# A change to a kernel

A Trainium2 kernel in raw Bass. Each change is traced through the code before it is run; then its result is given, and at the end why.

## The inputs

From the reference program:

~~~python
D_MODEL = 1024
BATCH = 1
SEQ = 256
DEPTH = 2
CHUNK = 64
N_MIXERS = 2
N_LAYERS_A = (DEPTH + 1) // 2
N_LAYERS_B = DEPTH // 2
SGU_BLOCK = 128
SGU_WIDTH = 2 * D_MODEL
SGU_GROUPS = 16
SGU_GROUP_DIM = SGU_WIDTH // SGU_GROUPS
RWKV_HEAD_DIM = 64
RWKV_HEADS = D_MODEL // RWKV_HEAD_DIM
DECAY_LORA = 64
AAA_LORA = 64
MV_LORA = 32
GATE_LORA = 128
FFN_HIDDEN = 4 * D_MODEL
RMS_EPS = 1e-6
LN_EPS = 1e-5
GN_EPS = 64e-5
DEPTH_2 = 1
ATTN_HEADS = 8
HEAD_DIM = 64
ATTN_WIDTH = ATTN_HEADS * HEAD_DIM
Q_BLOCK = 128
POOL_WINDOWS = (2, 4, 8, 16)
POOL_GROUPS = len(POOL_WINDOWS)
POOL_WIDTH = D_MODEL - ATTN_WIDTH
POOL_GROUP_DIM = POOL_WIDTH // POOL_GROUPS
IN_WIDTH = 3 * ATTN_WIDTH + ATTN_HEADS + POOL_WIDTH
N_EXPERT_GROUPS = 4
EXPERTS_PER_GROUP = 8
TOP_K_EXPERT = 2
D_EXPERT = 256
N_MOD = 6
EPS = 1e-6
NEG_INF = -1e30
FGATE_BIAS_INIT = 3.0
_drawn_inputs = setup_inputs
def setup_inputs(seed=0):
    out = dict(first_inputs(seed))
    for name, value in second_inputs(seed + 1).items():
        if name != "x":
            out[name + "_2"] = value
    return out
def setup_inputs(seed=0):
    import zlib
    import numpy as np
    out = dict(_drawn_inputs(seed))
    spreads = {}
    factors = {'sgu_b_in': 4.034,
     'sgu_ln_g': 3.485,
     'sgu_ln_b': 6.029,
     'rwkv_w_lora_a': 8.0,
     'rwkv_w_lora_b': 8.0,
     'rwkv_a0': 3.892,
     'rwkv_k_k': 4.035,
     'rwkv_k_a': 3.482,
     'rwkv_ln_g': 4.721,
     'rwkv_ln_b': 7.67,
     'norm_mix_g_2': 8.0,
     'norm_ffn_g_2': 4.723,
     'norm_final_g_2': 8.534,
     'b_fgate_2': 37.508,
     'pool_scale_2': 2.828,
     'b_router_group_2': 8.0,
     'b_router_expert_2': 8.0}
    for name, (base, spread) in spreads.items():
        noise = np.random.default_rng([zlib.crc32(name.encode()), seed]).standard_normal(out[name].shape)
        drawn = base * np.exp(spread * noise) if base else spread * noise
        out[name] = __import__('jax').numpy.asarray(drawn.astype(out[name].dtype))
    for name, factor in factors.items():
        out[name] = (out[name] * factor).astype(out[name].dtype)
    return out
~~~

## The kernel

This version passes the check below. Parts that the changes do not touch are left out, as marked.

~~~python
from contextlib import ExitStack
import numpy as np
import concourse.bass as bass
from concourse import mybir
F32 = mybir.dt.float32
F32R = mybir.dt.float32r
ALU = mybir.AluOpType
ACT = mybir.ActivationFunctionType
AX = mybir.AxisListType
P = 128
SEQ, D = 256, 1024
TT = SEQ // P
# ... lines 13 to 110 left out
def build(nc, a, out):
    with ExitStack() as ctx:
        sems = {}
        def sem(name):
            if name not in sems:
                sems[name] = ctx.enter_context(nc.semaphore(name))
            return sems[name]
# ... lines 118 to 246 left out
        picked = [tiles(slot(4 + b)) for b in range(2)]
# ... lines 248 to 257 left out
        ps = ctx.enter_context(nc.psum_tensor("ps", [P, 8, 512], F32))
# ... lines 259 to 264 left out
        def part(b):
# ... lines 266 to 278 left out
        def _(sp):
# ... lines 280 to 351 left out
            with sp.Fori(0, EXPERTS // 4 - 1) as i:
                for pr in range(2):
                    pair_loads([i * 4 + (4 + 2 * pr + s_) for s_ in range(2)], 2 * pr,
                               i * 2 + (pr + 1), i * 2 + (pr + 1))
# ... lines 356 to 380 left out
        def _(act):
# ... lines 382 to 538 left out
                                       ACT.Copy).then_inc(sem("y_state"), 1)
                act.wait_ge(sem("y_mm"), 2 * NCH)
                act.dma_start(r_lnrow[:, 0, :], a["rwkv_ln_g"].to_broadcast([P, D])).then_inc(sem("ln_in"), 16)
                act.dma_start(r_lnrow[:, 1, :], a["rwkv_ln_b"].to_broadcast([P, D])).then_inc(sem("ln_in"), 16)
                act.dma_start(r_gb, a["rwkv_g_lora_b"][0]).then_inc(sem("gb_in"), 16)
                act.wait_ge(sem("to_root"), 2)
                act.activation(gst[:, 32:64], gst[:, 32:64], ACT.Sqrt).then_inc(sem("root"), 1)
                for c in range(4):
                    hi(FIRST["rwkv_o"] + c + AHEAD)
            ffn(0, FIRST["ffn0"])
            def gates_and_mixer():
                act.wait_ge(sem("ada_used"), 27)
                act.dma_start(gates[:, 0, :], a["b_ada_2"][:, 2 * D:3 * D].to_broadcast([P, D])
                              ).then_inc(sem("gate_in"), 16)
                act.dma_start(gates[:, 1, :], a["b_ada_2"][:, 5 * D:6 * D].to_broadcast([P, D])
                              ).then_inc(sem("gate_in"), 16)
                for t in range(TT):
                    act.wait_ge(x_part, 4 * 3 + 2 * t + 2)
                    act.activation(tiles(slot(4), 2)[:, t, :], Xv[:, t, :], ACT.Square, scale=D ** -0.5,
                                   accum_out=ss_first[:, t:t + 1]).then_inc(sem("norm_ss"), 1)
                    act.wait_ge(sem("norm_ss"), TT * nth("f") + t - 1)
                    act.activation(std_first[:, t:t + 1], ss_first[:, t:t + 1], ACT.Sqrt, bias=eps
                                   ).then_inc(sem("norm_std"), 1)
                for t in range(TT):
                    act.wait_ge(sem("scaled_x"), t + 1)
                    act.activation(tiles(slot(4), 2)[:, t, :], scaled_x[:, t, :], ACT.Square, scale=D ** -0.5,
                                   accum_out=ss[:, t:t + 1]).then_inc(sem("norm_ss"), 1)
                    act.wait_ge(sem("norm_ss"), TT * nth(4) + t - 1)
                    act.wait_ge(sem("eps_first"), t + 1)
                    act.activation(std[:, t:t + 1], ss[:, t:t + 1], ACT.Sqrt, bias=eps_first[:, t:t + 1]
                                   ).then_inc(sem("norm_std"), 1)
                act.wait_ge(sem("modcol"), 1)
                gains(4, HhT, lambda j: gain2[:, j:j + 1], lambda j: modcol[:, j:j + 1])
                act.wait_ge(sem("gate_mm"), 9)
                act.dma_start(slot(7), a["pool_matrices"]).then_inc(sem("pool_in"), 16)
                for c in range(8):
                    act.wait_ge(used, FIRST["in2"] + c + 1)
                    if c < 4:
                        act.activation((qT if c < 2 else kT)[:, 2 * (c % 2):2 * (c % 2) + 2, :],
                                       ps[:, 4 + c, :].rearrange("p (f n) -> p f n", f=2), ACT.Copy,
                                       scale=HD ** -0.5 if c < 2 else 1.0).then_inc(sem("in2_copied"), 1)
                    elif c % 2:
                        for t in range(TT):
                            act.activation((vtm if c < 6 else utm)[:, t, :], ps[:, c - 1 + t, :], ACT.Copy
                                           ).then_inc(sem("in2_copied"), 1)
                    hi(FIRST["in2"] + c + AHEAD)
                    if c == 3:
                        fl = f_tmp[:, 16:32].rearrange("p (t n) -> p t n", t=TT)
                        act.wait_ge(sem("f_negabs"), 1)
                        act.activation(fl, fl, ACT.Exp).then_inc(sem("f_ln"), 1)
                        act.wait_ge(sem("f_ln"), 1)
                        act.activation(fl, fl, ACT.Ln, bias=1.0).then_inc(sem("f_ln"), 1)
                for h in range(AH):
                    st = att_stat[:, h % 2, :]
                    act.wait_ge(sem("att_max"), h + 1)
                    p_ = prob[:, h % 2, :]
                    act.activation(p_[:, 0:P], p_[:, 0:P], ACT.Exp, bias=st[:, 0:1], accum_out=st[:, 2:3])
                    act.activation(p_[:, P:3 * P], p_[:, P:3 * P], ACT.Exp, bias=st[:, 1:2],
                                   accum_out=st[:, 3:4]).then_inc(sem("att_exp"), 1)
                for c in range(4):
                    hi(FIRST["out2"] + c + AHEAD)
            def moe():
                act.dma_start(iota, a["iota"]).then_inc(sem("iota_in"), 16)
                squares(5, 5)
                gains(5, r_h, lambda j: gain2[:, 8 + j:9 + j], lambda j: modcol[:, 24 + j:25 + j])
                act.wait_ge(sem("norm_xn"), TT * 6)
                for t in range(TT):
                    act.activation(tiles(XhT[:, t, :]), by_rows(t), ACT.Copy, scale=rstd[:, t:t + 1]
                                   ).then_inc(sem("x_hi"), 1)
                act.dma_start(finrow, a["norm_final_g_2"].unsqueeze(0).to_broadcast([P, D])
                              ).then_inc(sem("fin_in"), 16)
                act.wait_ge(sem("ro_logits"), 1)
                act.activation(ro[:, 72:80], ro[:, 72:80], ACT.Exp).then_inc(sem("ro_exp"), 1)
                act.wait_ge(sem("ro_logits"), 2)
                act.activation(ro[:, 200:202], ro[:, 200:202], ACT.Exp).then_inc(sem("ro_exp"), 1)
                def copy_picked(buf, part, bank):
                    for f in range(2):
                        k = 2 * part + f
                        ins = act.activation(picked[buf][:, k, :], ps[:, bank, QUAD * f:QUAD * (f + 1)],
                                             ACT.Identity, scale=gain2[:, 8 + k:9 + k], bias=modcol[:, 24 + k:25 + k])
                    ins.then_inc(sem("picked"), 1)
                for part in range(4):
                    act.wait_ge(sem("gather_mm"), part + 1)
                    copy_picked(0, part, 4 + part)
                def two_quads(i):
                    for q in range(2):
                        for pr in range(2):
                            m = 2 * q + pr
                            act.wait_ge(sem("gate_up_mm"), i * 4 + (m + 1))
                            act.activation(e_silu, ps[:, 6, 0:DE].rearrange("p (f k) -> p k f", k=2), ACT.Silu
                                           ).then_inc(sem("e_silu"), 1)
                            act.wait_ge(sem("gather_mm"), i * 8 + (4 * q + 2 * pr + 5))
                            copy_picked(1 - q, 2 * pr, 7)
                            act.wait_ge(sem("scatter_copied"), i * 2 + (q + 1))
                            act.wait_ge(sem("down_mm"), i * 4 + (m + 1))
                            for half in range(2):
                                ins = act.activation(Yh[:, 512 * half:512 * (half + 1)], ps[:, 4 + half, :], ACT.Copy,
                                                     scale=wslot[:, q, pr:pr + 1])
                            ins.then_inc(sem("Y_hi"), 1)
                            act.wait_ge(sem("gather_mm"), i * 8 + (4 * q + 2 * pr + 6))
                            copy_picked(1 - q, 2 * pr + 1, 7)
                with act.Fori(0, EXPERTS // 8) as i:
                    two_quads(i)
                act.wait_ge(sem("moe_index"), 1)
                more = act.value_load(moe_index[0:1, EXTRA:EXTRA + 1], min_val=0, max_val=EXTRA)
                with act.If(more > 0):
                    with act.Fori(EXPERTS // 8, (EXPERTS + EXTRA) // 8) as i:
                        two_quads(i)
                squares("g", 6)
            rwkv()
            ffn(1, FIRST["ffn1"])
            gates_and_mixer()
            moe()
        @block.vector
        def _(dve):
            chained = [0]
            chain = sem("dve_chain")
            def do(ins):
                chained[0] += 1
                ins.then_inc(chain, 1)
            def settle():
                dve.wait_ge(chain, chained[0])
            def scales(m):
                for t in range(TT):
                    dve.wait_ge(sem("norm_std"), TT * nth(m) + t - 1)
                    do(dve.reciprocal(rstd[:, t:t + 1], std[:, t:t + 1]))
                    settle()
                    dve.tensor_scalar(tiles(diag[:, :], TT)[:, t, :], ident, rstd[:, t:t + 1], None, ALU.mult
                                      ).then_inc(sem("norm_xn"), 1)
            def lows(m, gain):
                for j in range(KT):
                    dve.wait_ge(sem("norm_hi"), 4 * m + j // 2 + 1)
                    dve.scalar_tensor_tensor(HlT[:, j, :], ps[:, 4 + j // 2, 256 * (j % 2):256 * (j % 2 + 1)], gain(j),
                                             HhT[:, j, :].bitcast(F32), ALU.mult, ALU.subtract
                                             ).then_inc(sem("norm_h"), 1)
            def add_to_x(name, last):
                before = ACC_BEFORE[name] + (21 if name in ("ffn0", "ffn1") else 0)
                for b in range(4):
                    if b < 3:
                        dve.wait_ge(acc_done, before + b + 1)
                    else:
                        dve.wait_ge(used, last)
                    dve.tensor_tensor(part(b), ps[:, b, :], part(b), ALU.add).then_inc(x_part, 1)
            do(dve.memset(eps, EPS))
            dve.memset(zeros, 0.0).then_inc(sem("zeros"), 1)
            dve.wait_ge(sem("ident_in"), 16)
            scales(0)
            dve.wait_ge(hi_done, 1)
            dve.tensor_tensor(wlo[0][:, :], raw[0][:, :], whi[0][:, :].bitcast(F32), ALU.subtract).then_inc(lo_done, 1)
            dve.wait_ge(sem("col_in"), 16)
            lows(0, lambda j: colv("norm_mix0", j))
            v = slot(5, 2).rearrange("p (t d) -> p t d", t=TT)
            bin_row = slot(7)
            dve.wait_ge(sem("bin_in"), 16)
            for c in range(4):
                dve.wait_ge(used, FIRST["sgu_v"] + 2 * c + 2)
                for t in range(TT):
                    ins = dve.tensor_tensor(v[:, t, 512 * c:512 * (c + 1)], ps[:, 2 * (c % 2) + t, :],
                                            bin_row[:, 512 * c:512 * (c + 1)], ALU.add)
                ins.then_inc(sem("v_biased"), 1)
            wsT = slot(10)
            dve.wait_ge(sem("gating_in"), 32)
            dve.memset(tiles(wsT, SG)[CH:P, :, 0:CH], 0.0).then_inc(sem("ws_masked"), 1)
            dve.wait_ge(sem("v_gelu"), 4)
            for t in range(TT):
                for q in range(4):
                    do(dve.bn_stats(bns[:, (4 * t + q) * 6:(4 * t + q + 1) * 6], v[:, t, 512 * q:512 * (q + 1)]))
# ... lines 706 to 1011 left out
            def gated_add(m, done, before, last):
                tmp = tiles(slot(7 if m else 4), 4)
                for b in range(4):
# ... lines 1015 to 1021 left out
                    dve.tensor_tensor(part(b), part(b), tmp[:, b, :], ALU.add).then_inc(x_part, 1)
# ... lines 1023 to 1122 left out
            def moe():
# ... lines 1124 to 1249 left out
                def two_quads(i):
                    for q in range(2):
                        for pr in range(2):
                            m = 2 * q + pr
                            if pr == 0:
# ... lines 1255 to 1272 left out
                            if pr == 0:
# ... lines 1274 to 1281 left out
                            for half in range(2):
                                h = slice(512 * half, 512 * (half + 1))
                                ins = dve.scalar_tensor_tensor(Yl[:, h], ps[:, 4 + half, :], wslot[:, q, pr:pr + 1],
# ... lines 1285 to 1317 left out
        def _(pe):
# ... lines 1319 to 1672 left out
                    if h >= 2:
                        pe.wait_ge(sem("att_max"), h - 1)
                    for o, t, s_ in ((slice(0, P), 0, P), (slice(P, 3 * P), 1, SEQ)):
                        tok = slice(P * t, P * (t + 1))
                        pe.matmul(ps[:, h % 2, o], qT[f, j, tok], kT[f, j, 0:s_], start=True, stop=True)
                    for o, t, s_ in ((slice(0, P), 0, P), (slice(P, 3 * P), 1, SEQ)):
                        tok = slice(P * t, P * (t + 1))
                        ins = pe.matmul(ps[:, 2 + h % 2, o], f_a[:, tok], f_bh[:, h, 0:s_], start=True, stop=True)
                    ins.then_inc(sem("score_mm"), 1)
                pe.wait_ge(sem("pool_done"), PG)
                scores(0)
                scores(1)
                for h in range(AH):
                    pe.wait_ge(sem("prob"), h + 1)
                    if h >= 2:
                        pe.wait_ge(sem("probT"), h - 1)
                    for b in range(3):
                        ins = pe.transpose(ps[:, 4 + h % 2, P * b:P * (b + 1)], prob[:, h % 2, P * b:P * (b + 1)], ident)
                    ins.then_inc(sem("probT_mm"), 1)
                    if h + 2 < AH:
                        scores(h + 2)
                    pe.wait_ge(sem("probT"), h + 1)
                    j, f = h // 2, slice(HD * (h % 2), HD * (h % 2 + 1))
                    if j >= 2:
                        pe.wait_ge(sem("att_done"), j - 1)
                    V = [vtm[:, t, HD * h:HD * (h + 1)] for t in range(TT)]
                    o, pT = ps[f, 6 + j % 2, 0:SEQ], probT[:, h % 2, :]
                    pe.matmul(o[:, 0:P], V[0], pT[:, 0:P], start=True, stop=True)
                    pe.matmul(o[:, P:SEQ], V[0], pT[:, P:2 * P], start=True, stop=False)
                    pe.matmul(o[:, P:SEQ], V[1], pT[:, 2 * P:3 * P], start=False, stop=True).then_inc(sem("av_mm"), 1)
                for c in range(4):
                    n = have(FIRST["out2"] + c)
                    if c < 2:
                        pe.wait_ge(sem("att_done"), 4)
                    accumulate(n, C2hT[:, 2 * c:2 * c + 2, :], C2lT[:, 2 * c:2 * c + 2, :], c == 0, c == 3, c == 3)
            def moe():
                norm(5)
                pe.wait_ge(sem("norm_hi"), 4 * 6)
                for t in range(TT):
                    for k in range(KT):
                        ins = pe.matmul(ps[:, 6, NR * t:NR * (t + 1)], r_h[:, k, P * t:P * (t + 1)], w_r[:, k, :],
                                        start=k == 0, stop=k == KT - 1)
                ins.then_inc(sem("ro_mm"), 1)
                pe.wait_ge(sem("chosen"), 1)
                chosen = ro[:, 384:448].rearrange("p (t e) -> p t e", t=TT)
                for t in range(TT):
                    for s_ in range(TT):
                        pe.matmul(ps[:, 7, EXPERTS * t:EXPERTS * (t + 1)], cum[:, s_, P * t:P * (t + 1)],
                                  chosen[:, s_, :], start=s_ == 0, stop=s_ == TT - 1)
                for s_ in range(TT):
                    ins = pe.matmul(ps[:, 7, 64:64 + EXPERTS], cc("ones"), chosen[:, s_, :],
                                    start=s_ == 0, stop=s_ == TT - 1)
                ins.then_inc(sem("position_mm"), 1)
                def gather(buf, part, bank):
                    for f in range(2):
                        k = 2 * part + f
                        n = 0
                        for x in (XhT, XlT):
                            for t in range(TT):
                                ins = pe.matmul(ps[:, bank, QUAD * f:QUAD * (f + 1)], x[:, t, P * k:P * (k + 1)],
                                                GrT[buf][:, t, :], start=n == 0, stop=n == 3)
                                n += 1
                    ins.then_inc(sem("gather_mm"), 1)
                def scatter_transposes(buf, bank):
                    for pair in range(2):
                        for t in range(TT):
                            ins = pe.transpose(ps[:, bank, SEQ * pair + P * t:SEQ * pair + P * (t + 1)],
                                               tiles(Gw[buf], TT)[:, t, P * pair:P * (pair + 1)], ident)
                    ins.then_inc(sem("scatter_tp"), 1)
                def scatter_add(buf, pair, finish=False):
                    for t in range(TT):
                        w = scatter[buf][:, SEQ * pair + P * t:SEQ * pair + P * (t + 1)]
                        for half in range(2):
                            h = slice(512 * half, 512 * (half + 1))
                            pe.matmul(ps[:, 2 * t + half, :], w, Yh[:, h], start=False, stop=False,
                                      skip_group_check=True)
                            pe.matmul(ps[:, 2 * t + half, :], w, Yl[:, h], start=False, stop=False,
                                      skip_group_check=True)
                            if finish:
                                pe.matmul(ps[:, 2 * t + half, :], zeros, zero_cols, start=False, stop=True,
                                          skip_group_check=True).then_inc(sem("moe_done"), 1)
                pe.wait_ge(sem("one_hot"), 1)
                for part in range(4):
                    gather(0, part, 4 + part)
                for b in range(4):
                    pe.matmul(ps[:, b, :], zeros, zero_cols, start=True, stop=False, skip_group_check=True)
                def two_quads(i):
# ... lines 1760 to 1770 stand in the diff
                                        ins = pe.matmul(ps[CAP * s_:CAP * (s_ + 1), 6, DE * j:DE * (j + 1)],
                                                        picked[q][:, k, at:at + CAP], w[:, k, :],
                                                        start=k == 0, stop=k == KT - 1)
                            ins.then_inc(sem("gate_up_mm"), 1)
                            if pr == 0:
                                scatter_transposes(q, 7)
                            else:
                                pe.wait_ge(sem("scatter_copied"), i * 2 + (q + 1))
                            pe.wait_ge(sem("Y_lo"), i * 4 + (m + 1))
                            scatter_add(1 - q if pr == 0 else q, 1 - pr)
                            pe.wait_ge(sem("e_hid"), i * 4 + (m + 1))
                            for k in range(2):
                                ins = pe.transpose(ps[:, 6, P * k:P * (k + 1)], e_hid[:, k, :], ident)
                            ins.then_inc(sem("hidT_mm"), 1)
                            if pr == 0:
                                pe.wait_ge(sem("one_hot"), i * 2 + (q + 2))
                                pe.wait_ge(sem("scatter_copied"), i * 2 + (q + 1))
                            else:
                                pe.wait_ge(sem("picked"), i * 8 + (4 * q + 6))
                            gather(1 - q, 2 * pr, 7)
                            pe.wait_ge(sem("e_hidT"), i * 4 + (m + 1))
                            pe.wait_ge(sem(f"w_in{pr}2"), i * 64 + 32 * (q + 1))
                            for half in range(2):
                                for k in range(2):
                                    for s_ in range(2):
                                        w = w_e[2 * pr + s_][2][:, :].rearrange("p (k n) -> p k n", k=2)
                                        ins = pe.matmul(ps[CAP * s_:CAP * (s_ + 1), 4 + half, :],
                                                        e_hidT[:, k, CAP * s_:CAP * (s_ + 1)],
                                                        w[:, k, 512 * half:512 * (half + 1)], start=k == 0, stop=k == 1)
                            ins.then_inc(sem("down_mm"), 1)
                            pe.wait_ge(sem("picked"), i * 8 + (4 * q + 2 * pr + 5))
                            gather(1 - q, 2 * pr + 1, 7)
                with pe.Fori(0, EXPERTS // 8) as i:
                    two_quads(i)
                pe.wait_ge(sem("Y_lo"), EXPERTS // 2 + 1)
                pe.wait_ge(sem("moe_index"), 1)
                more = pe.value_load(moe_index[0:1, EXTRA:EXTRA + 1], min_val=0, max_val=EXTRA)
                with pe.If(more > 0):
                    with pe.Fori(EXPERTS // 8, (EXPERTS + EXTRA) // 8) as i:
                        two_quads(i)
                    pe.wait_ge(sem("Y_lo"), (EXPERTS + EXTRA) // 2 + 1)
                scatter_add(1, 1, True)
            ffn(0, FIRST["ffn0"])
            rwkv()
            ffn(1, FIRST["ffn1"])
            mixer2()
            moe()
def kernel(**inputs):
    import concourse.bacc as bacc
    from concourse.bass_utils import run_bass_kernel_spmd
    def columns(v):
        return np.asarray(v, np.float32).reshape(-1, P).T
    def interleaved(v):
        return np.asarray(v, np.float32).reshape(-1, P, KT).transpose(1, 0, 2).reshape(P, -1)
    g = {k: np.asarray(v) for k, v in inputs.items()}
    parts = {"norm_mix0": g["norm_mix_g"][0], "norm_mix1": g["norm_mix_g"][1],
             "norm_ffn0": g["norm_ffn_g"][0], "norm_ffn1": g["norm_ffn_g"][1],
             "b_in_u": g["sgu_b_in"][0, :SGU], "sgu_ln_g": g["sgu_ln_g"], "sgu_ln_b": g["sgu_ln_b"],
             "mu": g["rwkv_mu"], "w0": g["rwkv_w0"], "a0": g["rwkv_a0"], "k_k": g["rwkv_k_k"],
             "k_a": g["rwkv_k_a"], "r_k": g["rwkv_r_k"], "norm_mix2": g["norm_mix_g_2"],
             "norm_ffn2": g["norm_ffn_g_2"], "pool_scale": g["pool_scale_2"], "c": g["c_2"], "b_ada": g["b_ada_2"]}
    arrays = {name: np.ascontiguousarray(g[name]) for name in DIRECT}
    placed = {name: columns(v) for name, v in parts.items()}
    placed["norm_ffn2"] = interleaved(parts["norm_ffn2"])
    b_ada = parts["b_ada"].reshape(NMOD, D)
    placed["b_ada"] = np.concatenate([columns(b_ada[:3]), interleaved(b_ada[3:])], 1)
    arrays["cols"] = np.ascontiguousarray(np.concatenate([placed[name] for name, _ in COLS], 1))
    arrays["consts"] = shape_constants()
    arrays["iota"] = np.ascontiguousarray(np.broadcast_to(np.arange(QUAD, dtype=np.float32), (P, QUAD)))
    arrays["head_rows"] = head_rows()
    arrays["attention_consts"] = attention_constants()
    arrays["pool_matrices"] = pool_matrices().reshape(P, TT * PG * SEQ)
    def rows(w):
        return w.reshape(KT, P, -1).transpose(1, 0, 2)
    router = np.concatenate([g["w_router_group_2"][0], *g["w_router_expert_2"][0]], 1)
    arrays["w_small"] = np.ascontiguousarray(np.concatenate(
        [rows(g["w_in_2"][0][:, 3 * AW:3 * AW + AH]).reshape(P, -1), router.reshape(P, -1),
         g["w_pool_2"][0].transpose(1, 0, 2).reshape(P, -1)], 1))
    arrays["b_small"] = np.concatenate([g["b_fgate_2"].reshape(1, -1), g["b_router_group_2"].reshape(1, -1),
                                        g["b_router_expert_2"].reshape(1, -1)], 1)
# ... lines 1851 to 1858 left out
~~~

## The check

Each version is built for the chip and then run in the instruction-level simulator with its race detector on. The run must end, and the outputs must be finite and agree with the reference within bounds. A version can fail by a data race, a semaphore race, a deadlock, NaN or inf, wrong values, a read of memory that it has not written, or a refusal by the build. The simulator fills memory that was never written with NaN and refuses most reads of bytes that still belong to an earlier tile.

## Change 1, to the kernel above

~~~diff
--- before.py
+++ after.py
@@ -1760,11 +1760,11 @@
                     for q in range(2):
                         for pr in range(2):
                             m = 2 * q + pr
-                            if pr == 0:
-                                pe.wait_ge(sem("picked"), i * 8 + (4 * q + 4))
                             for j in range(2):
                                 pe.wait_ge(sem(f"w_in{pr}{j}"), i * 64 + 32 * (q + 1))
                                 for k in range(KT):
+                                    if pr == 0 and j == 0 and k % 2 == 0:
+                                        pe.wait_ge(sem("picked"), i * 8 + (4 * q + k // 2 + 1))
                                     for s_ in range(2):
                                         w = w_e[2 * pr + s_][j][:, :].rearrange("p (k n) -> p k n", k=KT)
                                         at = P * pr + CAP * s_
~~~

### Trace

1. Hunk by hunk. One hunk, inside the tensor engine's `two_quads`. It removes `pe.wait_ge(sem("picked"), i * 8 + (4 * q + 4))`, which stood ahead of all gate/up matmuls of a `pr == 0` pair. It adds, for `pr == 0`, `j == 0` and even `k`, a wait on `picked` for `i * 8 + (4 * q + k // 2 + 1)`. Touched: semaphore `picked`, reads of `picked[q][:, k, ...]`, writes of PSUM bank 6. No shape, tile or increment changes.

2. Who increments `picked`? Only `copy_picked` on the scalar engine, once per part, on the second of its two activations (f=1). Before the loop, `for part in range(4)` waits `gather_mm >= part + 1` and calls `copy_picked(0, part, 4 + part)`, giving counts 1, 2, 3, 4. Inside `two_quads`, each (q, pr) adds two: parts `2 * pr` and `2 * pr + 1` of buffer `1 - q`. At the start of quad (i, q) the total due is 8i + 4q + 4.

3. Do the new thresholds cover the data read?
 - i=0, q=0: k=0 waits 1, k=2 waits 2, k=4 waits 3, k=6 waits 4. Part p writes k = 2p and 2p+1 of `picked[0]`, complete at count p+1. Each k is covered.
 - i=0, q=1: `picked[1]` was filled at counts 5..8, and the waits are 4+1 to 4+4. Covered.
 - i=2, q=0: waits 17..20. The parts for `picked[0]` were copied in i=1, q=1, as counts 17..20. Covered.
 - Last static trip i=3, q=1: waits 29..32, matching. For j=1 and for `pr == 1`, the tensor queue has already passed the full count.
 The operand dependency closes with the f=1 activation: the scalar queue is strict FIFO, so its completion follows f=0.

4. Is the wait reusable without ambiguity? A single engine increments it in order and within a quad thresholds only rise: 1, 2, 3, 4, then the existing `i * 8 + (4 * q + 2 * pr + 5)` = 5 and `4 * q + 6` = 6. No semaphore race or circular wait follows, since the removed threshold was the largest of the new ones.

5. What else did the old wait order? It also held back the writes to bank 6. The printed target is `ps[CAP * s_:CAP * (s_ + 1), 6, DE * j:DE * (j + 1)]`. Which earlier readers of bank 6 exist? Before the loop, `gather(0, part, 4 + part)` fills banks 4, 5, 6 and 7. Part 2 lands in bank 6, columns 0 to 2*QUAD, and is read by `copy_picked(0, 2, 6)`. That read finishes only at `picked` = 3.

6. First trip by hand, i=0, q=0, pr=0, j=0. After the four gathers, the tensor engine issues zero matmuls into banks 0..3, then waits `w_in00 >= 32`, a weight-load count. At k=0 it waits `picked >= 1`, which says only that bank 4 was copied. It then issues the s_=0 and s_=1 matmuls with `start=True` into bank 6, columns 0:DE. k=1 follows with no wait, and k=2 and k=3 follow after `picked >= 2`, which says only that bank 5 was copied. Four k values write bank 6 before anything requires `copy_picked(0, 2, 6)` to have read it.

7. Could another wait close this? The weight loads come from DMA; the printed lines show the loop's loads paced by separate counts, and the first experts' loads do not need the part 2 copy. `gather_mm >= 3` on the scalar side orders gather before copy, not copy before the next overwrite. The zero matmuls only take time and touch other banks. No line between the gathers and the k=0 matmul mentions `picked` beyond 1, so nothing closes the question.

8. What does it touch? Partitions 0 to 2*CAP-1 and columns 0:DE overlap the f=0 activation's input over all partitions. The Trainium skill's PSUM page also says a tensor-engine write and a scalar-engine read on the same bank and quadrant at once collide, so even disjoint columns would not be safe.

9. Remaining places. Bank 7 is first rewritten by `scatter_transposes(q, 7)`, after the j=0 loop has reached k=6, hence `picked >= 4`; the part 3 read is ordered. On later trips bank 6 last held transposes, and `e_hidT` is waited for before the down matmuls, so bank 6 is free, and in-loop copies use bank 7. Banks 4 and 5 are rewritten only after the full count. The hole exists on the first quad only.

10. Weighing. Data coverage and counts are exact, but the entry to the loop loses the ordering between the scalar read of bank 6 and the first gate/up write. This is unordered on every run; wrong gathered values in k=4 or 5 would be a consequence of it. The forecast is that the race detector stops on bank 6 first.

Verdict before the run: it fails with a data race (chance of passing: 4 in 100).

### Result

The version failed with a data race.

~~~text
PsumBankConflict: PSUM bank conflict (core 0): Activation READ(ps) and the earlier PE WRITE(ps) both use PSUM bank 6, partitions 0-31, and nothing orders them: the earlier instruction is PE instruction #6169 and engine Activation is only synchronized with PE instructions through #6154.
Prior Instruction I-7356 :  PE Matmult out=[dt.float32@ps_set+3072:[[4096, 64], [1, 256]]] in=[dt.float32@w_e00_81_set+256:[[2048, 128], [1, 256]], dt.float32@arena_62_set+8448:[[23552, 128], [1, 64]]] start_tensor_calc=False stop_tensor_calc=False tile_size=(128, 64) tile_position=(0, 0) 
Current Instruction I-1251 : ACT Activation wait:S[gather_mm]>=3 out=[dt.float32@arena_62_set+9216:[[23552, 128], [1, 256]]] in=[dt.float32@ps_set+3072:[[4096, 128], [1, 256]], dt.float32@small_65_set+268:[[640, 128], [1, 1]], dt.float32@small_65_set+300:[[640, 128], [1, 1]], 0] func=ActivationFunctionType.Identity 
~~~

## Trying a fix

Steps 5 and 6 found this: PE instruction #6169 is the k=0 gate/up write of bank 6, and the Activation READ waiting gather_mm>=3 is copy_picked(0, 2, 6), unordered after picked >= 1. One entry wait for picked >= 3 supplies the order and leaves later quads' staggered waits alone.

~~~diff
--- before.py
+++ after.py
@@ -1757,4 +1757,5 @@
                 for b in range(4):
                     pe.matmul(ps[:, b, :], zeros, zero_cols, start=True, stop=False, skip_group_check=True)
+                pe.wait_ge(sem("picked"), 3)
                 def two_quads(i):
                     for q in range(2):
~~~

Count 3 comes from the second activation of part 2, so both bank 6 reads precede the first gate/up write. The four gathers already stand ahead of the wait, so it cannot close a circle. Part 3 is still covered at k=6, before bank 7 is rewritten. Later quads enter bank 6 after e_hidT. The remaining risk is a left-out line that relied on the full count; it looks small. Chance of passing: 92 in 100.

The patched version passed the check.

The run confirms that waiting for `picked` >= 3 at entry orders the bank 6 reads before the first gate/up write; the patched version was not run on a chip. The patch cures the fault. It gives up the stagger of k=0 to 3 on the first quad only. That later quads find bank 6 free after `e_hidT` rests on left-out vector engine lines; the check found no conflict there. "PE instruction #6169 is the k=0 gate/up write" is false: `start_tensor_calc=False` and the picked offset 8448, three k steps of 256 below 9216, make it k=1.

## Why change 1 failed

The deciding rule, from the Trainium skill's PSUM page and the message, is that a tensor-engine write and a scalar-engine read of one bank and quadrant must be ordered. Before the change, the `picked` wait for 4 ordered part 2's read before the first bank 6 write.

A chip could be harmed too: the read can return overwritten values, and the PSUM page reports collision errors and wrong reads (not run).

The trace in hindsight. Steps 5 and 6 decided it. The thresholds recount correctly, 17 to 20 and 29 to 32 included. Step 7's "the first experts' loads do not need the part 2 copy" rested on left-out lines. The failing run settles that doubt: the scalar engine's f=0 read and the k=1 write came out unordered, so no load count closed the gap. The patched version keeps the new thresholds and passes with the one wait added.

To carry over. When one full wait is split into per-part waits, check which PSUM bank each part is copied out of as well as which data it produces: the first write to a bank needs the count that proves its earlier contents were read.
